# A change to a kernel

A Trainium2 kernel in raw Bass. Each change is traced through the code before it is run; then its result is given, and at the end why.

## The inputs

From the reference program:

~~~python
D_MODEL = 2048
BATCH = 1
SEQ = 256
DEPTH = 1
N_MEM = 256
D_MIX = 2 * D_MODEL
D_SSD = D_MIX // 2
D_SC = D_MIX - D_SSD
SSD_HEADDIM = 64
SSD_HEADS = D_SSD // SSD_HEADDIM
SSD_GROUPS = 4
SSD_STATE = 128
SSD_CONV = 4
SSD_CHUNK = 256
D_XBC = D_SSD + 2 * SSD_GROUPS * SSD_STATE
DT_MIN = 1e-3
DT_MAX = 1e-1
SC_CONV = 3
SC_GROUPS = 16
XA_HEADS = 4
XA_HEADDIM = 128
D_XA = XA_HEADS * XA_HEADDIM
D_FF = ((8 * D_MODEL + 3 * 256 - 1) // (3 * 256)) * 256
NORM_EPS = 1e-5
D_IN_PROJ = D_SSD + D_XBC + SSD_HEADS + 3 * D_SC
IN_SPLITS = [D_SSD,
             D_SSD + D_XBC,
             D_SSD + D_XBC + SSD_HEADS,
             D_SSD + D_XBC + SSD_HEADS + D_SC,
             D_SSD + D_XBC + SSD_HEADS + 2 * D_SC]
D_MIX_2 = D_MODEL
D_POOL = D_MIX_2 // 4
D_HYENA = 3 * D_MIX_2 // 8
D_GMLP = D_MIX_2 - D_POOL - D_HYENA
POOL_WINDOWS = (2, 4, 8, 16)
N_POOL_GROUPS = len(POOL_WINDOWS)
POOL_GROUP_DIM = D_POOL // N_POOL_GROUPS
HYENA_GROUP_DIM = 128
CHUNK = 128
def setup_inputs(seed=0):
    out = dict(first_inputs(seed))
    for name, value in second_inputs(seed + 1).items():
        if name != "x":
            out[name + "_2"] = value
    return out
def setup_inputs(seed=0):
    import zlib
    import numpy as np
    out = dict(_drawn_inputs(seed))
    spreads = {}
    factors = {'ssd_conv_b': 3.171,
     'd_skip': 6.956,
     'ssd_norm': 4.543,
     'sc_norm': 4.616,
     'mem_norm': 8.0,
     'norm_xa': 8.0,
     'norm_ffn': 4.46,
     'pool_b_2': 6.734,
     'hy_short_b_2': 8.0,
     'hy_filt_freq1_2': 8.0,
     'hy_filt_freq2_2': 23.059,
     'gm_ln_g_2': 3.082,
     'gm_ln_b_2': 8.0,
     'ffn_conv_b_2': 5.179,
     'norm_ffn_2': 3.046}
    for name, (base, spread) in spreads.items():
        noise = np.random.default_rng([zlib.crc32(name.encode()), seed]).standard_normal(out[name].shape)
        drawn = base * np.exp(spread * noise) if base else spread * noise
        out[name] = __import__('jax').numpy.asarray(drawn.astype(out[name].dtype))
    for name, factor in factors.items():
        out[name] = (out[name] * factor).astype(out[name].dtype)
    return out
~~~

## The kernel

This version passes the check below. Parts that the changes do not touch are left out, as marked.

~~~python
import concourse.bass as bass
from concourse import mybir
F32 = mybir.dt.float32
F32R = mybir.dt.float32r
ALU = mybir.AluOpType
ACT = mybir.ActivationFunctionType
AX = mybir.AxisListType
D = 2048
FT = 44
UN = 1024
NRAW = 4
NW = 4
AHEAD = 3
SC = 128.0 ** -0.5
PARAMS = [
    ("norm_mix", 16), ("conv_w", 96), ("conv_b", 24), ("ssd_norm", 16), ("d_skip", 16),
    ("sc_w", 48), ("sc_norm", 16), ("mem_norm", 16), ("norm_xa", 16), ("norm_ffn", 16),
    ("norm_final", 16), ("norm_mix_2", 16), ("pool_b", 4), ("pool_scale", 4), ("hy_w", 54),
    ("hy_b", 18), ("hy_skip", 6), ("norm_ffn_2", 16), ("fc_w", 264), ("fc_b", 88),
    ("dt_bias", 1), ("a_log", 1), ("f_b1", 1), ("f_fr1", 1), ("f_b2", 1),
    ("f_fr2", 1), ("rcnt", 64),
]
POFF = {}
_o = 0
for _n, _c in PARAMS:
    POFF[_n] = _o
    _o += _c
NPAR = _o
MAP = {}
_o = 0
for _n, _c in [("hT", 4096), ("X1", 8192), ("XG", 8192), ("raw", NRAW * UN), ("wh", NW * UN), ("wl", NW * UN),
               ("par", NPAR), ("ident", 128), ("ones", 128), ("gg", 16), ("T", 13 * 256), ("R", 6 * 264), ("RS", 512),
               ("A", 13824)]:
    MAP[_n] = _o
    _o += (_c + 7) // 8 * 8
NWORDS = _o
class Col:
    def __init__(self, n, kind, i, src, c, groups, X, w, kn, ph, pair):
        self.n, self.kind, self.i, self.src, self.c = n, kind, i, src, c
        self.groups, self.X, self.w, self.kn, self.ph = groups, X, w, kn, ph
        self.pair = n % 2 if pair is None else pair
        self.before = self.behind = None
class Waits:
    def __init__(self, e):
        self.e, self.passed = e, {}
    def wait_ge(self, sem, n):
        if self.passed.get(id(sem), 0) < n:
            self.e.wait_ge(sem, n)
            self.passed[id(sem)] = n
EVAC = ("k", "u", "c", "b", "bc", "xs", "z", "q", "gate", "up", "hv", "hx1", "hx0", "pool", "gu")
CONV = {"c": 3, "bc": 4, "xs": 4, "hv": 3, "hx1": 3, "hx0": 3, "gate2": 3, "up2": 3}
PATTERN = {2: "CCCCCCCC", 3: "CCSCSCSC"}
NG = 9
NS = 4
def columns():
    cols, units = [], []
    def add(kind, i, src, c, groups, X, ph, w=256, kn=4, pair=None, run=True):
        col = Col(len(cols), kind, i, src, c, list(groups), X, w, kn, ph, pair)
        col.before = ([None] + [d for d in cols if d.pair == col.pair])[-1]
        cols.append(col)
        if run:
            units.extend((col, g) for g in col.groups)
        return col
    side = [add("u", 0, "w_sc", 0, range(4), "1", 0, run=False), add("c", 0, "w_sc", 16, range(4), "1", 0, run=False),
            add("b", 0, "w_sc", 8, range(4), "1", 0, pair=2, run=False)]
    units.extend((col, g) for g in range(4) for col in side)
    for j in range(1, 8):
        add("u", j, "w_sc", j, range(4), "1", 0)
        add("c", j, "w_sc", 16 + j, range(4), "1", 0)
        add("b", j, "w_sc", 8 + j, range(4), "1", 0)
        if j == 1:
            add("dt", 0, "w_dt", 0, range(2), "1", 0, w=128, kn=8)
    for c in range(4):
        add("bc", c, "w_zx", 16 + c, range(4), "1", 0)
    for g in range(4):
        for c in range(2):
            add("xs", 2 * g + c, "w_zx", 8 + 2 * g + c, range(4), "1", 0)
        for c in range(2):
            add("z", 2 * g + c, "w_zx", 2 * g + c, range(4), "1", 0)
        if g == 1:
            for c in range(8):
                add("r", c, "w_osc", c, (0, 1), "S", 0)
    for c in range(8):
        add("r", c, "w_osc", c, (2, 3), "S", 0)
    for c in range(8):
        add("r", c, "w_ossd", c, (0, 1), "Y", 0)
    for c in range(8):
        add("rn", c, "w_ossd", c, (2, 3), "Y", 1)
        if c % 4 == 3:
            add("k", c // 4, "w_k", c // 4, range(4), "M", 0)
    for c in range(2):
        add("q", c, "w_q", c, range(4), "1", 1)
    add("v", 0, "w_v", 0, range(8), "M", 0, w=512, kn=2)
    wo = [add("rn", c, "w_o", c, (0,), "O", 2, pair=2 + (c + 1) % 2 if c else None, run=False) for c in range(8)]
    side = [add("gate", 0, "w_gate", 0, range(4), "1", 2, run=False), add("up", 0, "w_up", 0, range(4), "1", 2, run=False)]
    units.extend((col, 0) for col in wo[0:4])
    for g in range(4):
        units.extend((col, g) for col in side)
        if g < 2:
            units.extend((col, 0) for col in wo[4 + 2 * g:6 + 2 * g])
    chunks = [range(8 * c, 8 * c + 8) for c in range(4)] + [range(32, 36), range(36, 44)]
    def group(q, ph):
        col = add("G", q, "w_gu", q - 2, (), "1", ph, w=512, pair=4, run=False)
        pattern = PATTERN.get(q, "SCSCSCSC")
        summed = iter(range(pattern.count("S")))
        plain = iter(range(pattern.count("S"), 8))
        for kind in pattern:
            if kind == "S":
                j = next(summed)
                units.extend((col, (part, j)) for part in "bacd")
            else:
                j = next(plain)
                units.extend((col, ("C", k)) for k in (2 * j, 2 * j + 1))
        return col
    def ffn1(ph, wg, wu, wd, after):
        for p in range(1, 4):
            add("gate", p, wg, p, range(4), "1", ph)
            add("up", p, wu, p, range(4), "1", ph)
        for q in range(2, 2 + NG):
            col = group(q, ph)
            if q in (2, 10):
                continue
            for c in range(8) if q == 3 else range(0, 4) if q % 2 == 0 else range(4, 8):
                add("r", c, wd, c, [k // 4 for k in chunks[q // 2 - 1][::4]], "F0", ph, pair=c % 2).behind = col
        for c in range(8):
            add("r", c, wd, c, (8,), "F0", ph, pair=c % 2).behind = col
        for c in range(8):
            add("rn", c, wd, c, (9, 10), "F0", after)
    def ffn2(ph, wg, wu, wd, after):
        done = 0
        for p in range(FT // 2):
            add("gate", 22 + p, wg, p, range(4), "1", ph)
            add("up", 22 + p, wu, p, range(4), "1", ph)
            while done < 4 and chunks[done][-1] < 2 * p:
                turned("o", chunks[done], wd, ph)
                done += 1
        turned("o", chunks[4], wd, ph)
        turned("on", chunks[5], wd, after)
    def turned(kind, chunk, wd, ph):
        for c in range(4):
            add(kind, c, wd, c, [k // 2 for k in chunk[::2]], "F1", ph, w=512, kn=2, pair=c if c > 1 else None)
    ffn1(2, "w_gate", "w_up", "w_down", 3)
    for kind, base, n in (("hv", 8, 3), ("hx1", 5, 3), ("gv", 14, 0), ("hx0", 2, 3), ("pool", 0, 2), ("gu", 11, 3)):
        for c in range(n):
            add(kind, c, "w_in_2", base + c, range(4), "1", 3)
        if kind == "gv":
            add("gv", 0, "w_gv0", 0, range(8), "1", 3, w=512, kn=2)
            add("gv", 1, "w_gv1", 0, range(4), "1", 3)
    for c in range(8):
        add("r", c, "w_out_2", c, (0, 1), "Z", 3)
    for c in range(8):
        add("rn", c, "w_out_2", c, (2, 3), "Z", 4)
    ffn2(4, "w_gate_2", "w_val_2", "w_down_2", 5)
    for col in cols:
        mine = [u for u, (c, g) in enumerate(units) if c is col]
        col.first, col.last = mine[0], mine[-1]
    return cols, units
COLS, UNITS = columns()
NU = len(UNITS)
def part(u):
    c, g = UNITS[u]
    return g[0] if c.kind == "G" else None
def loads():
    what, slot, free, nth = [], {}, [], {}
    for u, (c, g) in enumerate(UNITS):
        n = len(what)
        if part(u) == "b":
            q = len(nth) // 4
            what += [(c.src, c.c, 2 * g[1]), (c.src, c.c, 2 * g[1] + 1)]
            assert n % NRAW < NRAW - 1
            slot.update({u: n + 1, u + 1: n, u + 2: n, u + 3: n})
            nth.update({v: q for v in range(u, u + 4)})
            free += [(u + 1, 3 * q + 1), (u + 1, 3 * q + 3)]
        elif part(u) in (None, "C"):
            what.append((c.src, c.c, g[1] if c.kind == "G" else g))
            slot[u] = n
            free.append((u, 0))
    return what, slot, free, nth
LOADS, SLOT, FREE, NTH = loads()
GROUPS = [c for c in COLS if c.kind == "G"]
def jobs(u):
    c, (what, j) = UNITS[u]
    if what == "C":
        return [("P2", (j, 0), 1), ("P4", (j, 1), 1), ("P3", (j, 0), 0), ("P8", (j, 1), 0)]
    return {"b": [("P3", ("S", 3), 0), ("P2", (2 * j + 1, 0), 1)],
            "a": [("P1", (2 * j, 0), 0)],
            "c": [("P5", ("S", 0), 0), ("P7", ("S", 2), 1)],
            "d": [("P6", ("S", 1), 0), ("P4", (2 * j + 1, 1), 1)]}[what]
ENDS = {}
for _u in range(NU):
    if UNITS[_u][0].kind == "G":
        for _key, _, _ in jobs(_u):
            _c = UNITS[_u][0].i
            ENDS[_c, _key] = (ENDS.get((_c, _key), (_u,))[0], _u)
def of(kind):
    return [c for c in COLS if c.kind == kind]
def convs(col):
    return CONV.get(col.kind + "2" if col.kind in ("gate", "up") and col.ph == 4 else col.kind, 0)
def tables():
    ev = cv = rt = rd = 0
    EV, CV, RT, RD, prev = {}, {}, {}, {}, {}
    last = {}
    taken = {}
    for c in COLS:
        if c.kind in EVAC:
            ev += 2
        if convs(c):
            cv += 2 * (convs(c) - 1)
        if c.kind == "r":
            rt += 2
            rd += 2
        if c.kind == "rn":
            rd += 2 if c.src == "w_o" else 4
        if c.kind in ("o", "on") and c.c < 2:
            rd += 2
        EV[c.n], CV[c.n], RT[c.n], RD[c.n] = ev, cv, rt, rd
        for what, has in (("EV", c.kind in EVAC or c.kind == "r" or (c.kind == "rn" and c.ph == 3)), ("R", convs(c)),
                          ("S", c.kind in ("c", "b", "bc", "xs", "gate", "up", "hx1", "pool", "gu") or (c.kind == "rn" and c.i))):
            if has:
                prev[what, c.n] = last.get((what, c.n % 2))
                last[what, c.n % 2] = c
        if c.kind in ("r", "rn"):
            for i in range(2):
                prev["h", c.n, i] = taken.get(2 * c.c + i)
                taken[2 * c.c + i] = c if c.kind == "r" else None
    return EV, CV, RT, RD, prev
EVN, CVN, RTN, RDN, PREV = tables()
U_OSC = [[c for c in COLS if c.src == "w_osc"][7].last, [c for c in COLS if c.src == "w_osc"][-1].last]
U_OSSD = [c for c in COLS if c.src == "w_ossd"][-1].last
U_X1 = [max(c.last for c in COLS if c.X == "1" and c.ph == ph) for ph in range(5)]
U_O = [c for c in COLS if c.src == "w_o"][-1].last
U_V = of("v")[0].last
U_O0 = [c for c in COLS if c.src == "w_o"][0].first
U_DOWN = [[c for c in COLS if c.src == w] for w in ("w_down", "w_down_2")]
U_SUM = {c.i: max([u for u in range(c.first, c.last) if part(u) == "d"], default=None) for c in GROUPS}
U_OUT2 = [c for c in COLS if c.src == "w_out_2"][-1].last
SSD0 = {}
def slot_reader(f, kt):
    if kt < 16:
        return U_O if f == 0 else U_OUT2
    return [c for c in U_DOWN[f] if c.groups[0] * c.kn <= kt - 16 < (c.groups[-1] + 1) * c.kn][-1].last
def schedule():
    at = {}
    def put(s, piece, i):
        at.setdefault(s, []).append((piece, i))
    for k in range(4):
        put(-1, "split0", k)
        put(-1, "xgain", k)
    for k in range(4, 8):
        put(-1, "split0", k)
    for u, step in enumerate((0, 1, 2, 3, 3)):
        put(step, "split", u + 2)
    for step in range(4, NU - 3):
        put(step, "split", step + 3)
    for u in range(NU):
        if part(u) == "b":
            put(u - 3, "tc", u)
            put(u - 2, "td", u)
    for j in range(NS):
        s = GROUPS[0].first + 7 + 2 * j
        if j:
            put(s, "sb2", j - 1)
        put(s, "sb0", j)
        put(s + 1, "sb1", j)
        if j == NS - 1:
            put(s + 2, "sb2", j)
    for c in GROUPS:
        e = c.last
        if not U_SUM[c.i]:
            put(e + 1, "gsilu1", c)
            put(e + 1, "gprod", c)
            put(e + 3, "gtr", c)
            put(e + 4, "gsplit", c)
            continue
        put(U_SUM[c.i] + 1, "gsum0", c)
        put(U_SUM[c.i] + 2, "gsum1", c)
        put(e + 1, "gsum2", c)
        put(e + 2, "gsum3", c)
        put(e + 2, "gsilu1", c)
        put(e + 3, "gprod", c)
        put(e + 4, "gtr", c)
        put(e + 5, "gsplit", c)
    for k, step in enumerate((0, 0, 1, 1, 3, 3, 4, 4, 5, 6, 6, 7)):
        put(step, "xgain", 4 + k)
    for p, step in enumerate((2, 2, 3, 4, 5, 5, 6, 7)):
        put(step, "nsq", (0, p))
    put(8, "nadd", 0)
    put(9, "nmm", 0)
    def root(step, ni, d=(0, 1, 1, 2)):
        put(step, "nfin", ni)
        put(step + d[0], "nroot", ni)
        put(step + d[1], "nfinb", ni)
        put(step + d[2], "nbc", ni)
        put(step + d[3], "ntr", ni)
        put(step + d[3] + 1, "nrs", ni)
    root(10, 0)
    for st in range(2):
        put(40 + st, "tload", st)
        put(47 + 2 * st, "tsq", st)
    root(50, 1, (1, 2, 3, 5))
    s = of("z")[-1].last
    for j, d in ((0, 18), (3, 19), (1, 25), (2, 27)):
        put(s + d, "mload", j)
    for p, d in enumerate((21, 22, 24, 25, 33, 35, 37, 39)):
        put(s + d, "mgain", 2 * p)
        put(s + d + 1, "mgainl", 2 * p)
    for c in COLS:
        e = c.last
        es = max(e + 1, {"u": 13, "c": 13, "b": 14, "hv": U_DOWN[0][-1].last + 8}.get(c.kind, 0))
        if c.kind in ("gate", "up"):
            es = max(es, U_O + 7 if c.ph == 2 else U_OUT2 + 7)
        if c.kind in EVAC:
            put(e + 1, "ev", c)
            put(es, "evs", c)
        if c.kind == "v":
            put(e, "vcopy", 0)
            put(e + 1, "vcopy", 1)
        if c.kind == "dt":
            for n, d in enumerate((2, 7, 8, 12, 14, 18, 19)):
                put(e + d, "dt%d" % n, c)
            put(e + 16, "acsw", 0)
        if c.kind == "c":
            put(es + 1, "cmul", c)
            put(es + 2, "conv", c)
        if c.kind == "b":
            put(es + 1, "bmul", c)
            put(es + 2, "bsq", c)
            put(es + 3, "bsql", c)
            put(es + 5, "bmm", c)
            put(es + 6, "brs", c)
            put(es + 7, "brsa", c)
            put(es + (10 if c.i == 7 else 9), "brs2", c)
            put(es + (14 if c.i == 7 else 11), "bsplit", c)
        if c.kind in ("bc", "xs"):
            put(e + 2, "conv", c)
            put(e + 3, "silu", c)
        if c.kind == "bc" and c.i == 3:
            for g in range(4):
                put(e + 5, "cbm", g)
                put(e + 6 + g // 2, "cbv", g)
        if c.kind == "z":
            put(e + 2, "zsilu", c)
            if c.i % 2:
                for q in range(4):
                    j, n = 2 * c.i - 2 + q, 8 if c.i < 7 else 6
                    b = e + 3 + n * (q // 2)
                    SSD0[j] = b
                    put(b - 6 + q % 2, "ssdl", j)
                    put(b, "ssd0", j)
                    put(b + 1 + q % 2, "ssd1", j)
                    put(b + 2 + 2 * (q % 2), "ssd2", j)
                    put(b + n, "ssd3", j)
                    put(b + n + 1, "ssd4", j)
                    put(b + n + 2, "ssd5", j)
                    put(b + n + 3, "ssd6", j)
                b = e + (16 if c.i < 7 else 12)
                g = c.i // 2
                gs = {0: (0,), 1: (1,), 2: (), 3: (2, 3)}[g]
                for g in gs:
                    put(b + 8, "sn0", g)
                    put(b + 10, "sn1", g)
                    put(b + 11, "sn1b", g)
                    put(b + 12, "snb", g)
                    put(b + 13, "snt", g)
                    put(b + 14, "snc", g)
                for m in range(2 * len(gs)):
                    s = max(b + 15, U_OSC[gs[0] // 2] + 1) + m
                    put(s, "sn2", (gs[m // 2], m % 2))
                    put(s + 1, "sn2h", (gs[m // 2], m % 2))
                    put(s + 2, "sn2l", (gs[m // 2], m % 2))
        if c.kind == "r":
            put(e + 1, "res", c)
        if c.kind == "rn":
            put(e + 1, "resn", c)
            d = 1 if c.i == 7 else 2
            put(e + d, "gain", c)
            ni = c.ph + 1
            put(e + d, "nsq", (ni, c.i))
            if c.ph == 3:
                put(e + d, "nsq2", c.i)
            if c.i == 7:
                if c.ph == 3:
                    put(e + 2, "nadd2", 0)
                    put(e + 3, "nmm2", 0)
                put(e + 2, "nadd", ni)
                put(e + 3, "nmm", ni)
                root(e + 4, ni, (0, 1, 1, 3 if ni == 4 else 2))
                if c.src == "w_out_2":
                    for q in range(4):
                        put(e + 14 + 8 * (q // 2), "htr", q)
                    for q in range(2):
                        for st in range(2):
                            put(e + 15 + 2 * q + st, "hev", (q, st))
                    put(e + 16, "gload", 0)
                if c.ph == 3:
                    put(e + 5, "nfin2", 0)
                    put(e + 6, "nfin2b", 0)
                    put(e + 6, "nbc2", 0)
                    put(e + 7, "ntr2", 0)
                    put(e + 8, "nrs2", 0)
# ... lines 401 to 456 left out
        if c.kind == "hv" and c.i == 0:
            put(c.first, "bload", 0)
        if c.kind == "hx1":
            put(e + 3, "zmul", c)
# ... lines 461 to 484 left out
                put(b + 10 + n, "gm", n)
        if c.kind == "pool":
            if c.i == 0:
                for n in range(3):
                    put(c.first + (13, 17, 25)[n], "hout", n)
                    put(c.first + (14, 18, 26)[n], "houth", n)
            for i in range(2):
                put(e + 2 + i, "pool0", 2 * c.i + i)
                put(e + 5 + i, "pool1", 2 * c.i + i)
                put(e + 6 + i, "pool2", 2 * c.i + i)
        if c.kind == "gu":
            put(e + 2, "ugelu", c)
            put(e + 3, "umul", c)
            put(e + 4, "umulh", c)
    for step in at:
        at[step].sort(key=lambda p: (p[0] not in ("ev", "res", "resn", "ores", "vcopy", "vgelu", "nrs", "nrs2") and p != ("nadd", 0)) + (p[0] == "ssd3"))
    return at
ONE = [(k, 0, m) for k in range(8) for m in range(2)]
EVEN = [(k, i, m) for k in range(4) for i in range(2) for m in range(2)]
HEAD = ([(k, i, m) for m in range(2) for k in range(2) for i in range(2)] + [(2, i, m) for m in range(2) for i in range(2)] +
        EVEN[12:])
TWOS = [(k, i, m) for k in range(4) for m in range(2) for i in range(2)]
OTHER = {"nmm", "nmm2", "ntr", "ntr2", "snt", "bmm", "dt5", "cbm", "ssd0", "ssd3", "sn0", "fz1m", "fz2m", "fhm", "fkm", "ztm", "zfm", "zim",
         "gmm", "pool1", "att0", "att3", "htr", "gtr"}
def unit_orders():
    broken = {s + 1: {piece for piece, i in PLAN[s]} & OTHER for s in STEPS if s >= 0}
    starts = sorted({0, *(s for s, other in broken.items() if other and s < NU),
                     *(u for u in range(1, NU) if UNITS[u - 1][0].src in ("w_v", "w_o", "w_down_2", "w_gv1", "w_gu") and
                       UNITS[u][0].src != UNITS[u - 1][0].src)})
    order = []
    for a, b in zip(starts, starts[1:] + [NU]):
        if broken.get(a, set()) - {"bmm", "fhm"}:
            order += [TWOS if q == 0 else HEAD if q % 4 == 1 else EVEN for q in range(b - a)]
        else:
            order += [HEAD if q % 4 == 0 else EVEN for q in range(b - a)]
    order[0] = EVEN
    return order
PLAN = schedule()
STEPS = sorted(PLAN)
ORDER = unit_orders()
XCH = ((0, 1), (1, 2), (2, 4), (4, 8), (8, 12), (12, 16))
def halves(u):
    return 4 * u + 4 if u < 2 else u + 7
def program(nc, T_):
    guards = []
    def sem(name):
        g = nc.semaphore(name)
        guards.append(g)
        return g.__enter__()
    BASE = (nc.sbuf_base + 31) // 32 * 32
    slab = nc.sbuf_tensor("slab", [128, NWORDS + 8], F32)
    slab.__enter__()
    def at(name, words, dt=F32, base=None):
        return nc.alloc_sbuf_tensor_at(name, [128, words], dt, offset=4 * MAP[base or name] + BASE)
    hT = at("hT", 4096)
    X1 = at("X1", 8192, F32R)
    XG = at("XG", 8192, F32R)
    Gf = at("Gf", 8192, F32, base="XG")
    raw = at("raw", NRAW * UN)
    wh = at("wh", NW * UN, F32R)
    wl = at("wl", NW * UN, F32R)
    par = at("par", NPAR)
    ident = at("ident", 128)
    ones = at("ones", 128)
    gg = at("gg", 16)
    Tt = at("T", 13 * 256)
    Rt = at("R", 6 * 264)
    RS = at("RS", 512)
    A = at("A", 13824)
    XM = at("XM", 13824, F32R, base="A")
    pguards = [nc.psum_tensor(f"ps{i}", [128, 512], F32) for i in range(8)]
    banks = [g.__enter__() for g in pguards]
    d_raw = [sem(f"d_raw{i}") for i in range(NRAW)]
    d_x = [sem(f"d_x{i}") for i in range(len(XCH))]
    d_part = [sem(f"d_part{i}") for i in range(4)]
    d_par0, d_par, d_ident, d_mask, d_f1, d_f2, d_b2 = (sem("d_" + n) for n in ("par0", "par", "ident", "mask", "f1", "f2", "b2"))
    d_out = [sem(f"d_out{i}") for i in range(3)]
    hi, lo, mm, mm0, mmv = sem("hi"), sem("lo"), sem("mm"), sem("mm0"), sem("mmv")
    evA, evD, evS, cvA, cvV = (sem(n) for n in ("evA", "evD", "evS", "cvA", "cvV"))
    rA, rD, rP = sem("rA"), sem("rD"), sem("rP")
    mh, ml, x1h, x1l = sem("mh"), sem("ml"), sem("x1h"), sem("x1l")
    bsh, bsl, yh, yl, oh, ol, ph, pl, poh, pol, hoh, hol, guh, gul = (sem(n) for n in (
        "bsh", "bsl", "yh", "yl", "oh", "ol", "ph", "pl", "poh", "pol", "hoh", "hol", "guh", "gul"))
    sq, acc, fold, nmm, nsq, nv = (sem(n) for n in ("sq", "acc", "fold", "nmm", "nsq", "nv"))
    sq2, acc2, fold2, nmm2, fA, fv, hA, hP = (sem(n) for n in ("sq2", "acc2", "fold2", "nmm2", "fA", "fv", "hA", "hP"))
    s_ones, s_pad, s_gg, vc = (sem(n) for n in ("ones", "pad", "gg", "vc"))
    d_tok, tsq, nbc, ntr, nrs = [sem(f"d_tok{i}") for i in range(2)], sem("tsq"), sem("nbc"), sem("ntr"), sem("nrs")
    snb, snt, snc = (sem(n) for n in ("snb", "snt", "snc"))
    cG, bG, bsq, bsqV, gn, brA, br = (sem(n) for n in ("cG", "bG", "bsq", "bsqV", "gn", "brA", "br"))
    dtA, dtV, dtP, xbc, cb, cbv, zs = (sem(n) for n in ("dtA", "dtV", "dtP", "xbc", "cb", "cbv", "zs"))
    d_acs, d_bb = sem("d_acs"), [sem(f"d_bb{i}") for i in range(3)]
    sT, sx, sR, sE, sMg, sMv, sY, s4, s5, sS, s6 = (sem(n) for n in (
        "sT", "sx", "sR", "sE", "sMg", "sMv", "sY", "s4", "s5", "sS", "s6"))
    snm, snA, snv, yv = (sem(n) for n in ("snm", "snA", "snv", "yv"))
    qk, sm, dv, ex, pt, ptc, pv = (sem(n) for n in ("qk", "sm", "dv", "ex", "pt", "ptc", "pv"))
    gs, pr = sem("gs"), sem("pr")
    fP, fV, fl, fsA, fsV = sem("fP"), sem("fV"), sem("fl"), sem("fsA"), sem("fsV")
    zm, zP, zA, zfP, zfA, zfV, zkV, zkG, ziP, ziV, hoV = (sem(n) for n in (
        "zm", "zP", "zA", "zfP", "zfA", "zfV", "zkV", "zkG", "ziP", "ziV", "hoV"))
    vg_s, lnV, lnA, lnG, gP, gV, ug, um = (sem(n) for n in ("vg", "lnV", "lnA", "lnG", "gP", "gV", "ug", "um"))
    pV, pP, p2V = (sem(n) for n in ("pV", "pP", "p2V"))
    htP, htA, og, outA, outV = (sem(n) for n in ("htP", "htA", "og", "outA", "outV"))
    tS, gE, gD, gT, sbA, sbV = ex, sm, dv, qk, pt, ptc
    TS, GE, GD, GT, SBA, SBV = 8, 16, 16, 4, 4, 4
    def gE0(c):
        return GE + sum(3 if U_SUM[d.i] else 2 for d in GROUPS[:c.i - 2])
    def gD0(c):
        return GD + sum(10 if U_SUM[d.i] else 2 for d in GROUPS[:c.i - 2])
    def P(name, i=0, p=128):
        return par[0:p, POFF[name] + i:POFF[name] + i + 1]
    def a_(off, n, p=128):
        return A[0:p, off:off + n]
    def tile(i, n=1):
        return Tt[:, 256 * i:256 * (i + n)]
    def EVb(c, i=0, n=1):
        return tile(2 * (c.n % 2) + i, n)
    def Sb(c, i=0, n=1):
        return tile(4 + 2 * (c.n % 2) + i, n)
    def Rb(c, i):
        k = 2 * (c.n % 2) + i
        return Rt[:, 264 * k:264 * k + 264]
    def hp(q, st):
        return hT[:, 1024 * q + 512 * st:1024 * q + 512 * st + 512]
    def ocol(a, st, n=1):
        return vT[:, 160 + a + st:160 + a + st + n]
    gfin = lambda q: a_(4096 + 512 * q, 512)
    def bank(c, i):
        return banks[2 * c.pair + i]
    def dx(k):
        return d_x[[k < b for a, b in XCH].index(True)]
    def hk(k, n=1):
        return hT[:, k * 256:(k + n) * 256]
    def Xhi(X, k):
        return X[:, k * 512:k * 512 + 256]
    def Xlo(X, k):
        return X[:, k * 512 + 256:k * 512 + 512]
    def rsb(ni):
        i = (ni + 1) % 2
        return RS[:, 256 * i:256 * i + 256]
    gU, gV_, gW, gX = (tile(4 + 2 * i, 2) for i in range(4))
    Tc, Td = a_(7680, 1024), a_(8704, 1024)
    Sx = lambda j: XM[:, 3584 + 1024 * j:4608 + 1024 * j]
    F2 = lambda k: XG[:, 512 * (k % 16):512 * (k % 16) + 1024].rearrange("p (k n) -> p k n", k=2)
    def gbank(c, key):
        if c.i == 2:
            gate, up = [d for d in COLS if d.kind in ("gate", "up") and d.ph == 2][-2:]
            return {"P2": bank(gate, 0), "P4": bank(gate, 1), "P3": bank(up, 0), "P8": bank(up, 1)}[key]
        return banks[{"P1": 0, "P6": 1, "P5": 2, "P7": 3, "P2": 4, "P3": 5, "P4": 6, "P8": 7}[key]]
    def tbank(c, m):
        return banks[m if c.i == 2 else 4 + m]
    def source(u):
        r, what = SLOT[u] % NRAW, part(u)
        if what == "c":
            return Tc
        if what == "d":
            return Td
        return raw[:, r * UN + (512 if what == "a" else 0):(r + 1) * UN]
    def parted(ring, u):
        b = u % NW
        return ring[:, b * UN:b * UN + (512 if part(u) == "a" else UN)]
    memT = a_(8192, 4096)
    tok = lambda st: a_(4096 + 2048 * st, 2048)
    MORD = (0, 1, 2, 3, 12, 13, 14, 15, 4, 5, 6, 7, 8, 9, 10, 11)
    kT = lambda i: a_(12288 + 256 * i, 256)
    vv = lambda mt: Gf[:, 2048 + 512 * mt:2560 + 512 * mt]
    VC = of("v")[0]
    Uo, Co, Vo = ([a_(o + 256 * i, 256) for i in range(2)] for o in (12288, 12800, 13312))
    V2 = a_(13312, 512)
    gsh, gsl, onesr = XM[:, 0:512], XM[:, 512:1024], XM[:, 1024:1152]
    gsq, gv_, gu_, gy_ = (a_(2048 + 512 * i, 512) for i in range(4))
    XS = lambda j: a_(2048 + 256 * (j % 8), 256)
    ZS = lambda j: a_(4096 + 256 * (j % 8), 256)
    BT = lambda g: a_(6144 + 256 * g, 256)
    CT = lambda g: a_(7168 + 256 * g, 256)
    cbm = lambda g: a_(8192 + 384 * g, 384)
    mask = a_(9728, 384)
    dtb = [a_(10112 + 256 * i, 256, 32) for i in range(8)]
    acs = dtb[7]
    dcol = a_(12160, 128)
    Dd = lambda q: a_((10112, 12288)[q], 768)
    Mm = lambda q: a_((10880, 13056)[q], 768)
    xdt = lambda q: a_((11648, 6144)[q], 256)
    bb = lambda q: a_(6400 + 512 * q, 512)
    acs_dram = nc.dram_tensor("acs_rows", (16, 512), F32).ap()
    sacc = lambda g: tile(8 + g % 2)
    srs = lambda g: Rt[:, 264 * (4 + g % 2) + 3:264 * (4 + g % 2) + 259]
    vT = tile(12)
    qT = lambda hd: Gf[:, 3072 + 256 * hd:3328 + 256 * hd]
    Pp = lambda hd: Gf[:, 4096 + 512 * hd:4608 + 512 * hd]
    PT = lambda hd: Gf[:, 6144 + 512 * hd:6656 + 512 * hd]
    st_ = lambda hd, st, i: a_(13312 + 16 * hd + 8 * st + i, 1)
    KS = a_(0, 3072).rearrange("p (m c) -> p m c", m=4)
    Fm, IF = a_(3072, 512), a_(3584, 512)
    dec, w3, hf = a_(5888, 1536), a_(7424, 1536), a_(8960, 3072)
    feat, w1, w2 = a_(12032, 256, 33), a_(12288, 64, 33), a_(12352, 128, 64)
    fz, fk_, fz2 = a_(12480, 256, 64), a_(12736, 256), a_(12992, 256)
    w3h, w3l, fzs = XM[:, 4096:5632], XM[:, 7424:8960], XM[:, 13248:13504]
    fmh, fml = XM[:, 13312:13824], XM[:, 3072:3584]
    fsh = lambda st, q: XM[:, (4096, 7424)[q] + 768 * st:(4096, 7424)[q] + 768 * st + 768]
    fsl = lambda st, q: XM[:, 5888 + 768 * st:6656 + 768 * st] if q == 0 else XM[:, 8960 + 1536 * st:9728 + 1536 * st]
    zth, ztl = XG[:, 2048:3584], XM[:, 8960:10496]
    zT = lambda e_: a_(5888 + 256 * e_, 256)
    x0 = lambda e_: a_(7424 + 256 * e_, 256)
    vg = lambda e_: a_(8960 + 256 * e_, 256)
    ws, bs, wp = a_(10496, 768), a_(11264, 768), a_(12032, 512)
    ce, cones = a_(12544, 280), a_(12832, 256)
    gain2, zt, vt = Gf[:, 0:1536], Gf[:, 2048:3584], Gf[:, 6656:8192]
    zf = [v.rearrange("p (m c) -> p m c", m=4) for v in (Gf[:, 5120:6656], a_(4096, 1536))]
    zd = lambda h2, q: zt[:, 768 * q + 384 * h2:768 * q + 384 * h2 + 384]
    zta, ztb, ztc = (Gf[:, 3584 + 384 * i:3584 + 384 * i + 384] for i in range(3))
    def norm_of(c):
        return 1 if c.kind == "k" else c.ph + 1 if c.ph else 0
    def kt_in(kt):
        return kt if kt < 8 else kt - 36
    def pl_in(kt):
        if kt < 8:
            return kt
        return 2 * (kt // 4) + kt % 4 // 2 + 4 if kt < FT else kt - FT + 8 + 2 * NG
    def ev_done(c):
        if c.kind == "r":
            return rP, RTN[c.n]
        if c.kind == "rn":
            return (acc2, c.i) if c.i < 7 else (nmm2, 1)
        return evD, EVN[c.n]
    def s_done(c):
        n = 2 * c.i + 2
        if c.kind == "rn":
            return (acc, 7 * c.ph + c.i) if c.i < 7 else (nmm, c.ph + 1)
        return {"c": (cG, n), "b": (bG, n), "bc": (xbc, n), "xs": (xbc, n + 8), "gate": (pr, kt_in(n - 1) + 1), "up": (pl, pl_in(n - 1) + 1),
                "hx1": (zm, n), "pool": (pV, 7 * n), "gu": (gul, n)}[c.kind]
    def xtile(c, k):
        if c.X == "M":
            return XM, k, ml, MORD.index(k) + 1
        if c.X == "1":
            return X1, k, x1l, 16 * c.ph + k + 1
        if c.X == "S":
            return XG, k, bsl, k + 1
        if c.X == "Y":
            return XG, k, yl, k + 1
        if c.X == "O":
            return XG, k, ol, k + 1
        if c.X == "Z":
            return (XG, k, *((pol, k + 1) if k < 4 else (hol, k - 3) if k < 10 else (gul, k - 9)))
        return XG, k % 16, pl, pl_in(FT * int(c.X[1]) + k) + 1
    def ev_out(c, i):
        if c.kind == "k":
            return kT(2 * c.i + i)
        if c.kind == "u":
            return Uo[i]
        if c.kind == "z":
            return ZS(2 * c.i + i)
        if c.kind == "q":
            return qT(2 * c.i + i)
        if c.kind != "c" and convs(c):
            return Rb(c, i)[:, 3:259]
        return Sb(c, i)
    def conv_out(c, i):
        if c.kind == "c":
            return Co[i]
        if c.kind == "hv":
            return zT(2 * c.i + i)
        if c.kind == "hx0":
            return x0(2 * c.i + i)
        return Sb(c, i)
    def conv_of(c, i):
        n = 2 * c.i + i
        return {"c": (1, "sc_w", 16, n, None), "bc": (0, "conv_w", 24, 16 + n, "conv_b"), "xs": (0, "conv_w", 24, n, "conv_b"),
                "hv": (2, "hy_w", 18, 12 + n, "hy_b"), "hx1": (2, "hy_w", 18, 6 + n, "hy_b"), "hx0": (2, "hy_w", 18, n, "hy_b"),
                "gate": (2, "fc_w", 88, n - 44, "fc_b"), "up": (2, "fc_w", 88, n, "fc_b")}[c.kind]
    def col_of(ni, a, n=2):
        return vT[:, 64 + 8 * ni + a:64 + 8 * ni + a + n]
    def col2(a):
        return vT[:, 112 + a:114 + a]
    def cols_sn(g, a):
        return vT[:, 120 + 8 * g + a:122 + 8 * g + a]
    def sbank(g):
        return banks[7 if g == 3 else 6]
    def sn_at(g, n):
        if g < 2:
            return 5 * g + n
        return 9 + g if n == 1 else 11 + 4 * (g - 2) + n
    def nbank(ni):
        return banks[4 if ni in (2, 4, 5) else 6]
    def spread(ni):
        return tile(8 if ni == 0 else 10 if ni == 1 else 9)
    def norm_gain(ph, k):
        if ph == 3:
            return gg[:, k:k + 1]
        return P({1: "norm_xa", 2: "norm_ffn", 4: "norm_ffn_2"}[ph], k)
    def sq_of(ni, p, c):
        if p == 0:
            return tile(8, 2)
        return Sb(c, 0, 2) if c else tile(4 + 2 * (p % 2), 2)
    def no(ni):
        return ni - (ni > 1)
    RN = {c.ph + 1: [d for d in COLS if d.kind == "rn" and d.ph == c.ph] for c in of("rn")}
    MEAN = 1.0 / D
    EPS = [1e-5, 1e-5, 1e-5, 1e-5, 1e-5, 1e-6, 1e-6]
    def sync(e):
        w = Waits(e)
        def load(n):
            src, a, b = LOADS[n]
            r = n % NRAW
            if n >= NRAW:
                u, t = FREE[n - NRAW]
                w.wait_ge(lo, halves(u))
                if t:
                    w.wait_ge(tS, TS + t)
            e.dma_start(raw[:, r * UN:(r + 1) * UN], T_[src][a, b]).then_inc(d_raw[r], 16)
        def loadx(n):
            a, b = XCH[n]
            e.dma_start(hT[:, 256 * a:256 * b], T_["xT"][:, 256 * a:256 * b]).then_inc(d_x[n], 16)
# ... lines 797 to 859 left out
    def tensor(e):
# ... lines 861 to 864 left out
        def group(u):
            c, (what, j) = UNITS[u]
            w.wait_ge(lo, halves(u))
            o = (u % NW) * UN
            for key, (k, h), half in jobs(u):
                b = gbank(c, key)[:, :]
                first, last = ENDS[c.i, key]
                if u == first:
                    if c.i == 2:
                        w.wait_ge(evD, EVN[GROUPS[0].n - (1 if key in ("P3", "P8") else 2)])
                    elif c.i == 3:
                        if key in ("P2", "P3", "P4", "P8"):
                            w.wait_ge(fV, 35)
                            w.wait_ge(fl, 6)
                        else:
                            w.wait_ge(pl, 10)
                    elif key in ("P2", "P3", "P4", "P8"):
                        w.wait_ge(gD, gD0(c) - (2 if U_SUM[c.i - 1] else 0))
                        w.wait_ge(pl, 8 + 2 * (c.i - 2))
                    else:
                        pair = 0 if key in ("P1", "P6") else 1
                        w.wait_ge(rD, RDN[[d for d in COLS if d.kind == "r" and d.n < c.n and d.pair == pair][-1].n])
                if k == "S":
                    w.wait_ge(sbV, SBV + 5 * j + 5)
                    xh, xl = (Sx(j)[:, p + 128 * h:p + 128 * h + 128] for p in (0, 512))
                else:
                    w.wait_ge(x1l, 16 * c.ph + k + 1)
                    xh, xl = (X1[:, 512 * k + p + 128 * h:512 * k + p + 128 * h + 128] for p in (0, 256))
                W1, W2 = (ring[:, o + 512 * half:o + 512 * half + 512] for ring in (wh, wl))
                e.matmul(b, xh, W1, start=u == first, stop=False)
                e.matmul(b, xh, W2, start=False, stop=False)
                t = e.matmul(b, xl, W1, start=False, stop=u == last)
            t.then_inc(mm, 1)
        def unit(u, tiles=range(8), halves_=(0, 1)):
            c, g = UNITS[u]
            if c.kind == "G":
                return group(u)
            if u == c.first and c.behind and U_SUM[c.behind.i]:
                w.wait_ge(gE, gE0(c.behind) + 1)
                w.wait_ge(gD, gD0(c.behind) + (4 if c.pair else 1))
            if u == c.first and c.src == "w_o" and c.i in (1, 2):
                w.wait_ge(ol, 2 * c.i)
            elif u == c.first and c.before:
                p = c.before
                if p.kind == "v":
# ... lines 910 to 921 left out
            if u > 1:
                w.wait_ge(lo, halves(u))
            st, sp = u == c.first, u == c.last
            if c.src == "w_gv1":
                for kk in range(c.kn):
# ... lines 927 to 978 left out
        def values(i, mt):
            w.wait_ge(ptc, i + 1)
            w.wait_ge(vc, mt + 1)
            t = e.matmul(banks[4 + i][:, 0:256], vv(mt)[:, 128 * i:128 * i + 128], PT(i)[:, 256 * mt:256 * mt + 256],
                         start=(mt == 0), stop=(mt == 1))
            if mt:
                t.then_inc(pv, 1)
        def turn(dst, src, n=128, p=128):
            return e.transpose(dst, src, ident[0:p, 0:p])
# ... lines 988 to 1220 left out
    def scalar(e):
        w = Waits(e)
        def copy(out, in_, scale=1.0):
            return e.activation(out, in_, ACT.Copy, scale=scale)
# ... lines 1225 to 1230 left out
        for s in STEPS:
            for piece, i in PLAN[s]:
# ... lines 1233 to 1510 left out
                if piece == "sb0":
# ... lines 1512 to 1516 left out
                    for n in range(2):
                        w.wait_ge(x1l, 16 * 2 + 2 * i + n + 1)
                        copy(Tc[:, 256 * n:256 * n + 256], hk(2 * i + n), P("norm_ffn", 2 * i + n)).then_inc(sbA, 1)
                if piece == "sb2":
                    w.wait_ge(sbV, SBV + 5 * i + 4)
                    copy(Sx(i)[:, 0:512], Tc[:, 512:1024]).then_inc(sbA, 1)
                if piece == "gsum0":
                    w.wait_ge(mm, U_SUM[i.i] + 1)
# ... lines 1525 to 1615 left out
    def vector(e):
        w = Waits(e)
        def tt(out, a, b, op):
            return e.tensor_tensor(out, a, b, op)
        def ts(out, a, s1, s2, op0, op1=None):
            return e.tensor_scalar(out, a, s1, s2, op0, op1) if op1 is not None else e.tensor_scalar(out, a, s1, s2, op0)
        def stt(out, a, s1, b, op0, op1):
            return e.scalar_tensor_tensor(out, a, s1, b, op0, op1)
        for s in STEPS:
            for piece, i in PLAN[s]:
# ... lines 1626 to 1632 left out
                if piece == "tc":
                    q, n = NTH[i], SLOT[i + 1]
                    r = n % NRAW * UN
                    for m in (n, n + 1):
                        w.wait_ge(d_raw[m % NRAW], 16 * (m // NRAW + (m % NRAW > 0)))
                    w.wait_ge(sbA, SBA + 3 * NS)
                    w.wait_ge(sbV, SBV + 5 * NS)
                    if q:
                        w.wait_ge(lo, halves([u for u in NTH if NTH[u] == q - 1][2]))
                        w.wait_ge(tS, TS + 3 * q)
                    a, b = (v.rearrange("p (k n) -> p k n", k=2) for v in (Tc, raw[:, r + 512:r + 1536]))
                    tt(a, b, raw[:, r:r + 512].unsqueeze(1).to_broadcast([128, 2, 512]), ALU.subtract).then_inc(tS, 1)
                if piece == "td":
                    q, r = NTH[i], SLOT[i] % NRAW * UN
                    w.wait_ge(tS, TS + 3 * q + 1)
                    if q:
                        w.wait_ge(lo, halves([u for u in NTH if NTH[u] == q - 1][3]))
                    tt(Td[:, 0:512], raw[:, r:r + 512], Tc[:, 0:512], ALU.add).then_inc(tS, 1)
                    w.wait_ge(tS, TS + 3 * q + 2)
                    tt(Td[:, 512:1024], raw[:, r + 512:r + 1024], Td[:, 0:512], ALU.subtract).then_inc(tS, 1)
                if piece == "sb1":
                    A11, A21, A12, A22 = (Tc[:, 128 * n:128 * n + 128] for n in range(4))
                    S1, S2, S3, S4 = (Tc[:, 512 + 128 * n:640 + 128 * n] for n in range(4))
                    w.wait_ge(sbA, SBA + 3 * i + 2)
                    w.wait_ge(sbV, SBV + 5 * i)
# ... lines 1658 to 1663 left out
                if piece == "sb2":
                    w.wait_ge(sbA, SBA + 3 * i + 3)
                    tt(Sx(i)[:, 512:1024], Tc[:, 512:1024], Sx(i)[:, 0:512].bitcast(F32), ALU.subtract).then_inc(sbV, 1)
                if piece == "gsum0":
                    d = gD0(i)
# ... lines 1669 to 1815 left out
                if piece == "res":
                    c = i
                    for n in range(2):
# ... lines 1819 to 1829 left out
                        else:
                            if c.ph == 2:
                                w.wait_ge(sbA, SBA + 3 * NS)
                            w.wait_ge(x1l, 16 * c.ph + k + 1)
                            w.wait_ge(sq, 8 * c.ph + k // 2 + 1)
# ... lines 1835 to 2240 left out
        def add(out, a, b, op=ALU.add):
            return e.tensor_tensor(out, a, b, op)
# ... lines 2243 to 2323 left out
def kernel(**inputs):
# ... lines 2325 to 2329 left out
    I = {k: np.asarray(v) for k, v in inputs.items()}
    def pack(w, n=256, k=4):
        r, c = w.shape
        return np.ascontiguousarray(w.reshape(r // (128 * k), k, 128, c // n, n).transpose(3, 0, 2, 1, 4)).reshape(
            c // n, r // (128 * k), 128, k * n)
    def cols(v):
        return v.reshape(-1, 128).T
    def taps(w):
        return w.reshape(-1, 128).T
    def pad(v):
        o = np.zeros((128, 1), f)
        o[:v.shape[0], 0] = v
        return o
# ... lines 2343 to 2366 left out
    def fm(x):
        return np.ascontiguousarray(x.T.reshape(-1, 128, 256).transpose(1, 0, 2)).reshape(128, -1)
# ... lines 2369 to 2378 left out
    P = {
# ... lines 2380 to 2388 left out
        "f_b2": pad(np.tile(I["hy_filt_b2_2"][0], 2)), "f_fr2": pad(np.tile(I["hy_filt_freq2_2"][0], 2)),
# ... lines 2390 to 2398 left out
    E, O = ang[0:128], ang[128:256]
    def rows(m, k):
        return np.ascontiguousarray(m.astype(f).reshape(k, 128, -1).transpose(1, 0, 2)).reshape(128, -1)
# ... lines 2402 to 2410 left out
    arr["f_w2"] = np.tile(arr["f_w2"], (1, 2))
# ... lines 2412 to 2417 left out
    T_ = {k: nc.dram_tensor(f"in_{k}", v.shape, mybir.dt.from_np(v.dtype), kind="ExternalInput").ap() for k, v in arr.items()}
    T_["out"] = nc.dram_tensor("out_0", (128, 4096), F32, kind="ExternalOutput").ap()
# ... lines 2420 to 2424 left out
~~~

## The check

Each version is built for the chip and then run in the instruction-level simulator with its race detector on. The run must end, and the outputs must be finite and agree with the reference within bounds. A version can fail by a data race, a semaphore race, a deadlock, NaN or inf, wrong values, a read of memory that it has not written, or a refusal by the build. The simulator fills memory that was never written with NaN and refuses most reads of bytes that still belong to an earlier tile.

## Change 1, to the kernel above

~~~diff
--- before.py
+++ after.py
@@ -49,9 +49,9 @@
             self.passed[id(sem)] = n
 EVAC = ("k", "u", "c", "b", "bc", "xs", "z", "q", "gate", "up", "hv", "hx1", "hx0", "pool", "gu")
 CONV = {"c": 3, "bc": 4, "xs": 4, "hv": 3, "hx1": 3, "hx0": 3, "gate2": 3, "up2": 3}
-PATTERN = {2: "CCCCCCCC", 3: "CCSCSCSC"}
+PATTERN = {2: "CCCCCCCC", 3: "CCSSCSSC"}
 NG = 9
-NS = 4
+NS = 5
 def columns():
     cols, units = [], []
     def add(kind, i, src, c, groups, X, ph, w=256, kn=4, pair=None, run=True):
@@ -101,7 +101,7 @@
     chunks = [range(8 * c, 8 * c + 8) for c in range(4)] + [range(32, 36), range(36, 44)]
     def group(q, ph):
         col = add("G", q, "w_gu", q - 2, (), "1", ph, w=512, pair=4, run=False)
-        pattern = PATTERN.get(q, "SCSCSCSC")
+        pattern = PATTERN.get(q, "SCSSCSSC")
         summed = iter(range(pattern.count("S")))
         plain = iter(range(pattern.count("S"), 8))
         for kind in pattern:
@@ -257,7 +257,7 @@
             put(u - 3, "tc", u)
             put(u - 2, "td", u)
     for j in range(NS):
-        s = GROUPS[0].first + 7 + 2 * j
+        s = GROUPS[0].first + 5 + 2 * j
         if j:
             put(s, "sb2", j - 1)
         put(s, "sb0", j)
@@ -622,7 +622,7 @@
         i = (ni + 1) % 2
         return RS[:, 256 * i:256 * i + 256]
     gU, gV_, gW, gX = (tile(4 + 2 * i, 2) for i in range(4))
-    Tc, Td = a_(7680, 1024), a_(8704, 1024)
+    Tc, Td = a_(8704, 1024), a_(9728, 1024)
     Sx = lambda j: XM[:, 3584 + 1024 * j:4608 + 1024 * j]
     F2 = lambda k: XG[:, 512 * (k % 16):512 * (k % 16) + 1024].rearrange("p (k n) -> p k n", k=2)
     def gbank(c, key):
~~~

### Trace

1. The diff, hunk by hunk.
- `PATTERN[3]` goes from three S blocks to four, as `CCSSCSSC`. `NS` goes from 4 to 5. This touches the unit list, `LOADS`, `FREE`, `NTH`, and the `sbA`/`sbV` totals.
- The default pattern goes from four S to five, `SCSSCSSC`; two S blocks are now adjacent.
- The sb pieces start at `GROUPS[0].first + 5`, two steps earlier.
- `Tc` moves to A 8704..9728 and `Td` to 9728..10752; `Sx(4)` becomes 7680..8704.

2. Coverage of k. Group 3 has S j=0..3 and C j=4..7. Later groups have S j=0..4 and C j=5..7, so every pair is covered once. `Sx(4)` exists because NS=5, and the S unit waits `sbV, SBV + 5 * j + 5`, which is 29 for j=4. Five increments per j reach 4+25=29. Closed.

3. Does the assert `n % NRAW < NRAW - 1` still hold? S loads formerly stood at offsets that are multiples of 4; now 6 and 10 occur too. Loads before group 2: 12+84+2=98, bc 114, xs/z 178, w_osc 210, w_ossd and k 250, q 258, v 266, w_o and side 282, gate/up 306. Group 2 adds 16, so group 3 starts at 322, residue 2. Its S blocks start at 326, 328, 332, 334, residues 2, 0, 0, 2. Intervening r columns add 16 or 8, so later groups also start at residue 2. Residue 3 never occurs, and `raw[:, r + 512:r + 1536]` ends at 3584 at most, inside 4096.

4. Residue 0 is new for `tc`. Its wait is `16 * (m // NRAW + (m % NRAW > 0))`: m=328 gives 82 completions on `d_raw[0]`, where loads 0,4,...,328 number 83. That fits only if load 0 signals elsewhere; the four `d_part` semaphores and the `split0` pieces suggest so, but the issuing lines are left out. The formula already separates residue 0.

5. Adjacent S blocks, b units at u and u+4. The second `tc` is at step u+1 and rewrites `Tc`; it waits `lo` for unit u+2 (c), whose split was planned at u-1. The second `td` is at u+2 and waits `lo` for u+3 (d), split at u. `tS` also orders it: `TS + 3 * q` needs the first block's td, at u-2. The second block's c split, at u+3, follows both. All waits point backward in the plan, so no cycle and no overwrite.

6. Raw slots. S1 holds n,n+1 and S2 holds n+2,n+3. S2's loads reuse the slots of the preceding C pair (u-2,u-1), split at u-5 and u-4. The C loads after SS wait `lo` for u+1 and `tS` 3q+1 or 3q+3; slot n is read by tc and a, slot n+1 by tc, td and b. The two thresholds match those readers. S3 at u+10 has tc at u+7 and needs S2's release, complete in the plan by u+2. Closed.

7. sb timing. For j=0..4, sb0 is at first+5,7,9,11,13; the last sb1 is at +14 and sb2 at +15, as before. The first group 3 `tc` is at first+16+4-3=first+17 and waits `SBV + 5 * NS` and `SBA + 3 * NS`, so the `Tc` handover scales. `res` also waits `SBA + 3 * NS` before h is updated, which protects the hk(8), hk(9) reads.

8. Can the earlier sb0 stall on filter work? Its waits on scalar are left out. The scalar has already planned splits through first+8 by then, so the tensor queue can advance past first+5 without it. A cycle would need a filter piece that itself waits, through its queue or a semaphore, for scalar work from this sb0 on, and none is printed.

9. Memory of the filter. `Tc` now overlaps `hf` (8960..12032), and part of `w3l`/`fsl`; the old `Tc` (7680..8704) overlapped `fsh(…,1)`, and `Sx(0)`, `Sx(1)` overlap `fsh(…,0)`. The old sb0 therefore had to follow the last readers of the split filter; hf is an input to that split. The new overlap with `fsl(1,1)`, 10496..10752, comes only with td after `sbV` 29. The exact wait is unseen.

10. Later use: `ws` begins at 10496 and `bload` is planned at hv's first unit, so `Td` now shares 256 words with it. The last td-split unit is in group 10; 24 further r and rn columns stand between. `IF` at 3584, inside `Sx(0)`, is a similar reuse. The bload waits are left out.

11. Group evacuation: patterns still end in C, so `U_SUM` remains last-2; `gE0`/`gD0` do not depend on the S count. Banks follow `gbank` and start/stop follow `ENDS`.

12. Weighing: no printed line breaks. The riskiest access is the second `tc` over `Tc`, closed by its `lo` wait on unit c. Residual risk is a race through the new 9728..10752 extent or the earlier sb0. A pass is forecast.

Verdict before the run: it passes the check (chance of passing: 71 in 100).

### Result

The version passed the check. It also gave the right result on a Trainium2 chip.

## Why change 1 passed

A near version deadlocked:

~~~text
DeadlockException: Deadlock detected!
simulate(): machine quiescent with 27 timeline(s) still parked — deadlock:
  core 0 I-19952: parked on SemWait { wait: SyncWait { sync_type: semaphore, id: 220, ant_name: Some("ptc"), wait_mode: sem_ge_imm, wait_value: Some(29), wait_reg: None }, receive_overhead_ns: 7 }
  core 0 I-25946: parked on SemWait { wait: SyncWait { sync_type: semaphore, id: 218, ant_name: Some("ex"), wait_mode: sem_ge_imm, wait_value: Some(9), wait_reg: None }, receive_overhead_ns: 4 }
[cut]
~~~

From that version to this one:

~~~diff
--- before.py
+++ after.py
@@ -258,5 +258,5 @@
             put(u - 2, "td", u)
     for j in range(NS):
-        s = GROUPS[0].first + 7 + 2 * j
+        s = GROUPS[0].first + 5 + 2 * j
         if j:
             put(s, "sb2", j - 1)
~~~

The weakest place is the handover of `Tc` from the sb pieces to the first `tc`: the last `sb2` subtract and that `tc` are both on the vector queue. That `tc` waits at `w.wait_ge(sbV, SBV + 5 * NS)`, now 4 + 25 = 29, and the last increment comes from vector's own `sb2` for j=4. So `sb2` must stand earlier in the vector stream; the code decides this.

Group 3 follows group 2's 16 units directly, and two C blocks precede its first S, so its b unit is first+20 and `put(u - 3, "tc", u)` lands at first+17. With `s = GROUPS[0].first + 5 + 2 * j` the last `sb2` lands at first+15, two steps ahead.

In the near version, `+ 7` put that `sb2` at first+17 too. The `tc` pieces are put before the `NS` loop and the step sort is stable, with an equal key for both, so `tc` came first and waited for an increment behind it. The message fits: `sbV` is the semaphore `ptc`, parked at 29. The second park, `ex` at 9, is `tS` at 8 + 1, the result of that same `tc`; which queue holds it is not printed, likely a raw load or split that needs it.

The trace in hindsight. The forecast was right. Step 7 decided it: last `sb2` at first+15, first `tc` at first+17. It closed the handover without saying that a tie would put `tc` first and hang vector on itself, and step 12 named another access, the second `tc`, as riskiest.

Step 10 is false: "24 further r and rn columns stand between". After group 10 come 8 `r` and 8 `rn` columns, 16 in all, because q=10 hits `continue`.

Steps 4, 8, 9 and 10 rested in part on left-out lines. The pass settles their doubts for the simulator: the load 0 count, the earlier `sb0`, and the new extents over `hf`, `fsl` and `ws`. The chip run gave the right result.

To carry over. When a change adds trips to a planned loop whose total a later piece on the same queue waits for, recompute the step of the last increment and of the wait; if they share a step, work out the order within it, since a wait ahead of its own queue's increment hangs.
